# A change to a kernel

A Trainium2 kernel in raw Bass for eight cores. Each change is traced through the code before it is run; then its result is given, and at the end why.

## The inputs

From the reference program:

~~~python
D_MODEL = 1024
BATCH = 1
SEQ = 1024
DEPTH = 1
DN_HEADS = 8
DN_HEAD_DIM = 128
DN_WIDTH = DN_HEADS * DN_HEAD_DIM
DN_CONV = 4
DN_CHUNK = 64
SB_HEADS = 8
SB_HEAD_DIM = 128
SB_WIDTH = SB_HEADS * SB_HEAD_DIM
SB_BLOCK = 128
D_FF = 2816
FFN_CONV = 3
EPS = 1e-6
DN_QKV_END = 3 * DN_WIDTH
DN_A_END = DN_QKV_END + DN_HEADS
DN_B_END = DN_A_END + DN_HEADS
DN_G_END = DN_B_END + DN_WIDTH
SB_QKV_END = DN_G_END + 3 * SB_WIDTH
IN_WIDTH = SB_QKV_END + 2 * D_MODEL
SPLIT_IDX = (DN_QKV_END, DN_A_END, DN_B_END, DN_G_END, SB_QKV_END)
kernel_name = 'hybrid_gdn_stickbreak_convffn'
_drawn_inputs = setup_inputs
def setup_inputs(seed: int = 0) -> dict:
    key = jax.random.key(seed)
    ks = jax.random.split(key, 20)
    L = DEPTH
    nrm = lambda k, shape, fan_in: jax.random.normal(k, shape, jnp.float32) * (fan_in ** -0.5)
    gain = lambda k, shape: 1.0 + 0.02 * jax.random.normal(k, shape, jnp.float32)
    x = jax.random.normal(ks[0], (BATCH, SEQ, D_MODEL), jnp.float32)
    norm1_w = gain(ks[1], (L, D_MODEL))
    w_in = nrm(ks[2], (L, D_MODEL, IN_WIDTH), D_MODEL)
    dn_conv_w = nrm(ks[3], (L, DN_CONV, 3 * DN_WIDTH), DN_CONV)
    dn_A_log = jnp.log(jax.random.uniform(ks[4], (L, DN_HEADS), jnp.float32, 1.0, 16.0))
    dt = jnp.exp(jax.random.uniform(ks[5], (L, DN_HEADS), jnp.float32, np.log(1e-3), np.log(1e-1)))
    dn_dt_bias = dt + jnp.log(-jnp.expm1(-dt))
    dn_norm_w = gain(ks[6], (L, DN_HEAD_DIM))
    w_proj_dn = nrm(ks[7], (L, DN_WIDTH, D_MODEL), DN_WIDTH)
    w_proj_sb = nrm(ks[8], (L, SB_WIDTH, D_MODEL), SB_WIDTH)
    w_out = nrm(ks[9], (L, D_MODEL, D_MODEL), D_MODEL)
    norm2_w = gain(ks[10], (L, D_MODEL))
    ffn_w_up = nrm(ks[11], (L, D_MODEL, 2 * D_FF), D_MODEL)
    ffn_conv_w = nrm(ks[12], (L, FFN_CONV, 2 * D_FF), FFN_CONV)
    ffn_w_down = nrm(ks[13], (L, D_FF, D_MODEL), D_FF)
    norm_f_w = gain(ks[14], (D_MODEL,))
    return {'x': x, 'norm1_w': norm1_w, 'w_in': w_in, 'dn_conv_w': dn_conv_w,
            'dn_A_log': dn_A_log, 'dn_dt_bias': dn_dt_bias, 'dn_norm_w': dn_norm_w,
            'w_proj_dn': w_proj_dn, 'w_proj_sb': w_proj_sb, 'w_out': w_out,
            'norm2_w': norm2_w, 'ffn_w_up': ffn_w_up, 'ffn_conv_w': ffn_conv_w,
            'ffn_w_down': ffn_w_down, 'norm_f_w': norm_f_w}
def setup_inputs(seed=0):
    import zlib
    import numpy as np
    out = dict(_drawn_inputs(seed))
    spreads = {}
    factors = {'norm1_w': 3.724, 'dn_norm_w': 8.0, 'norm2_w': 12.62, 'norm_f_w': 8.264}
    for name, (base, spread) in spreads.items():
        noise = np.random.default_rng([zlib.crc32(name.encode()), seed]).standard_normal(out[name].shape)
        drawn = base * np.exp(spread * noise) if base else spread * noise
        out[name] = __import__('jax').numpy.asarray(drawn.astype(out[name].dtype))
    for name, factor in factors.items():
        out[name] = (out[name] * factor).astype(out[name].dtype)
    return out
~~~

## The kernel

This version passes the check below. Parts that the changes do not touch are left out, as marked.

~~~python
from contextlib import ExitStack
import numpy as np
import concourse.bass as bass
from concourse import mybir
P = 128
CORES = 8
F32 = mybir.dt.float32
F32R = mybir.dt.float32r
BF16 = mybir.dt.bfloat16
ALU = mybir.AluOpType
ACT = mybir.ActivationFunctionType
EPS = 1e-6
# ... lines 13 to 19 stand in the diff
OWN = P + HALO
QOWN = OWN + DN_TAPS - 1
O0 = P - HALO
# ... lines 23 to 29 stand in the diff
DN_V, DN_K, SB_V, SB_K = range(4)
DN_Q, DN_G, SB_Q = range(3)
BIG_UNITS, OWN_UNITS = 4, 3
OWN_RING = 3
def projection_parts():
    def frame(u):
        return [(u, half, k) for half in (0, 1) for k in range(8)]
# ... lines 37 to 44 stand in the diff
OWN_DONE = {u: t for (u, half, k), t in zip(PARTS, PART_SLOT) if half is None}
# ... lines 46 to 56 stand in the diff
    for n in range(8):
        pe += [f"ks{n}", f"vn{n}", f"ds{n}"]
        dve += ["s_init"] * (n == 0) + [f"r{n}"] + [f"s{n}"] * (n < 7)
        act += [f"vn{n}"]
    pe += ["ss"]
    act += ["sqo", "lno", "ero"]
    dve += ["no", "fo"]
    return numbered(pe), numbered(act), numbered(dve), numbered(pool)
D_PE, D_ACT, D_DVE, D_POOL = delta_steps()
SCANS = 4
A_PE = numbered(["v0", "v1", "z", "hz", "t1", "t0", "ht", "o"])
A_ACT = numbered(["v0", "v1", "keep1", "keep0", "beta1", "beta0", "hkeep", "hbeta", "t1", "t0", "o"])
A_DVE = numbered([f"scan{i}" for i in range(SCANS)] + [f"hscan{i}" for i in range(SCANS)] + ["ht"])
A_POOL = numbered(["a1", "a0", "ha"])
TAB_DVE = numbered(["wlow", "side", "ab", "y", "neg", "negabs", "softplus", "step", "G", "left", "nbeg"])
TAB_ACT = numbered(["whigh", "exp", "ea", "ln", "eg", "egl", "eglast", "beta"])
SILUS = numbered(["v0", "v1", "k0", "k1", "q", "g"])
CONVS = numbered([f"{name}{j}" for name in ("v0", "v1", "k0", "k1") for j in range(DN_TAPS)])
def step(h, table, name):
    return h * len(table) + table[name]
def build(nc, x_t, norm1, w_frame, w_own, w_ab, conv, a_log, dt_bias, dn_norm, w_tail, norm2,
          ffn_conv, norm_f, out):
    KB, T = x_t.shape[1], x_t.shape[2]
    D = KB * P
    TB = T // P
    FB = ffn_conv.shape[1] // 2
    SCALE = float(P) ** -0.5
    OWN_FIRST = T - OWN
    HKEYS = T - P
# ... lines 86 to 93 left out
    with whole:
        def sem(name):
            return whole.enter_context(nc.semaphore(name))
        def sb(name, shape, dt=F32, ctx=whole):
            return ctx.enter_context(nc.sbuf_tensor(name, shape, dt))
        identf, ones = sb("identf", [P, P]), sb("ones", [P, P])
# ... lines 100 to 103 left out
        rstd_rows = sb("rstd_rows", [P, T])
# ... lines 105 to 109 left out
        scratch = sb("scratch", [P, KB, T])
        xs = [scratch[:, i, :] for i in range(KB)]
        X, Y, Y2, C0, C1, dec, vb, kd = xs
        Cs, Ys = [C0, C1], [Y, Y2]
        R = sb("R", [P, T // 2])
        ck, nk, nv, sig = (sb(n, [P, T]) for n in ("ck", "nk", "nv", "sig"))
# ... lines 116 to 121 stand in the diff
        nq, eg = sb("nq", [P, 2 * P]), sb("eg", [P, 2 * P])
        cq, decT = sb("cq", [P, 2 * P]), sb("decT", [P, 2 * P])
        pre_q, sig_o = sb("pre_q", [P, QOWN]), sb("sig_o", [P, OWN])
        ng = [sb(f"ng{i}", [P, OWN]) for i in (0, 1)]
        nsq = [sb(f"nsq{i}", [P, OWN]) for i in (0, 1)]
        S, rr, vnew = sb("S", [P, P]), sb("rr", [P, P]), sb("vnew", [P, P])
        osq = sb("osq", [P, OWN])
        orow = osq
        sums, logs, rows = sb("sums", [P, 2, TB]), sb("logs", [P, 2, TB]), sb("rows", [P, 3, TB])
        inv = sb("inv", [P, TB])
        G, BETA, NBEG, EGL, EGLAST = range(5)
        tab = sb("tab", [P, HEADS, 5, TB])
        cwt = sb("cwt", [P, HEADS, 3, DN_TAPS])
# ... lines 135 to 141 stand in the diff
        z_pair = [psum[:, 2, :], psum[:, 3, :]]
        t_bank, ao_bank = psum[:, 4, :], psum[:, 5, :]
        side_bank = [t_bank, ao_bank]
        dbank = [psum[:, 6, :], psum[:, 7, :]]
        def own_bank(O, width):
            return (z_pair if O < OWN_UNITS * HEADS else gemm_bank)[O % 2][:, 0:width]
        raw_landed = [sem(f"raw_landed{i}") for i in (0, 1)]
        hi_split, lo_split = sem("hi_split"), sem("lo_split")
        gemm_halves, gemm_read = sem("gemm_halves"), sem("gemm_read")
        own_landed = [sem(f"own_landed{i}") for i in range(OWN_RING)]
        own_done, own_read = sem("own_done"), sem("own_read")
        conv_taps, q_taps = sem("conv_taps"), sem("q_taps")
        sigmoids, silus = sem("sigmoids"), sem("silus")
        delta_products, delta_act = sem("delta_products"), sem("delta_act")
        delta_vec, delta_pool = sem("delta_vec"), sem("delta_pool")
        attn_products, attn_act = sem("attn_products"), sem("attn_act")
        attn_vec, attn_pool = sem("attn_vec"), sem("attn_pool")
        gates_done, x_rstd = sem("gates_done"), sem("x_rstd")
        def chunk(n):
            return slice(n * P, (n + 1) * P)
        def halves(i):
            return slice(i * HALF, (i + 1) * HALF)
# ... lines 164 to 170 left out
        def load_unit(sp, U):
            if U >= 2:
                sp.wait_ge(hi_split, U - 1)
                sp.wait_ge(lo_split, U - 1)
            sp.dma_start(w_raw[U % 2][:, :, :], w_frame[U]).then_inc(raw_landed[U % 2], 16)
# ... lines 176 to 179 left out
        def split_hi(act, U):
            act.wait_ge(raw_landed[U % 2], 16 * (U // 2 + 1))
            if U >= 2:
                act.wait_ge(gemm_halves, 2 * U - 2)
            act.activation(w_hi[U % 2][:, :, :], w_raw[U % 2][:, :, :], ACT.Copy).then_inc(hi_split, 1)
        def split_lo(pool, U):
            pool.wait_ge(hi_split, U + 1)
            if U >= 2:
                pool.wait_ge(gemm_halves, 2 * U - 2)
            pool.tensor_tensor(w_lo[U % 2][:, :, :], w_raw[U % 2][:, :, :],
                               w_hi[U % 2][:, :, :].bitcast(F32), ALU.subtract).then_inc(lo_split, 1)
        def splits_at(h, t):
            made = []
            for u in range(BIG_UNITS):
                if head_of(h, u) is None:
                    continue
                U = unit(head_of(h, u), u) + 2
# ... lines 197 to 199 left out
        def own_products(pe, O, width, act_rows, ks=range(8)):
# ... lines 201 to 209 left out
        def first_tap(v, y, products, w, width, taps):
            v.scalar_tensor_tensor(out=y, in0=products, scalar=w[:, DN_TAPS - 1:DN_TAPS], in1=width,
                                   op0=ALU.mult, op1=ALU.mult).then_inc(taps, 1)
        def conv_tap(v, y, x, w, j, taps, value):
            v.wait_ge(taps, value - 1)
            v.scalar_tensor_tensor(out=y, in0=x, scalar=w[:, DN_TAPS - 1 - j:DN_TAPS - j], in1=y,
                                   op0=ALU.mult, op1=ALU.add).then_inc(taps, 1)
        def pe_project(pe, h, t, n1_hi, n1_lo, rows_wait=None, between=None):
            for (u, half, k), slot in zip(PARTS, PART_SLOT):
# ... lines 219 to 225 left out
                U = unit(head_of(h, u), u)
                if k == 0:
                    if half == 0:
                        pe.wait_ge(hi_split, U + 1)
                        pe.wait_ge(lo_split, U + 1)
                    if U:
                        pe.wait_ge(gemm_read, 2 * U + half - 1)
                if rows_wait is not None and U == 0:
                    rows_wait(pe, half, k)
                for j, (w, a) in enumerate(((w_hi, n1_hi), (w_hi, n1_lo), (w_lo, n1_hi))):
                    mm = pe.matmul(gemm_bank[half], w[U % 2][:, k, :], a[:, k, halves(half)],
                                   start=(k == 0 and j == 0), stop=(k == KB - 1 and j == 2))
                if k == KB - 1:
                    mm.then_inc(gemm_halves, 1)
                if between is not None:
                    between(u, KB * half + k)
        CONVOLVED = {DN_V: (nv, "v", 2), DN_K: (nk, "k", 1)}
        def act_project(act, h, t):
            for (u, half), done in HALF_DONE.items():
                if u in CONVOLVED and t == done + 5:
                    y, name, _ = CONVOLVED[u]
                    act.wait_ge(conv_taps, step(h, CONVS, f"{name}{half}3"))
                    if h or u == DN_K or half:
                        act.wait_ge(silus, silus_before(h, name, half))
                    act.activation(sig[:, halves(half)], y[:, halves(half)], ACT.Sigmoid).then_inc(sigmoids, 1)
            for u, done in OWN_DONE.items():
                O = own_unit(h, u)
                if u == DN_Q and t == Q_CONV + 4:
                    act.wait_ge(q_taps, DN_TAPS * (h + 1))
                    if h:
                        act.wait_ge(silus, step(h - 1, SILUS, "g"))
# ... lines 257 to 266 left out
        def normed(v, dst, products, width, signal):
            v.tensor_tensor(dst, products, rstd_rows[:, T - width:T], ALU.mult).then_inc(signal, 1)
        def vec_project(v, h, t):
            for (u, half), done in HALF_DONE.items():
                head = head_of(h, u)
                if t != done + 1 or head is None:
                    continue
                U = unit(head, u)
                v.wait_ge(gemm_halves, 2 * U + half + 1)
                if U == 0:
                    v.wait_ge(x_rstd, half + 1)
                if u in CONVOLVED:
                    y, name, row = CONVOLVED[u]
                    if h and half == 0:
                        v.wait_ge(*((delta_products, step(h - 1, D_PE, "v1")) if u == DN_V else
                                    (delta_act, step(h - 1, D_ACT, "ck"))))
                    first_tap(v, y[:, halves(half)], gemm_bank[half], cwt[:, h, row, :], rstd_rows[:, halves(half)],
                              conv_taps)
                    if half == 0 and (h or u == DN_K):
                        v.wait_ge(conv_taps, step(h, CONVS, "v13") if u == DN_K else step(h - 1, CONVS, "k13"))
                    dst = pre[:, DN_TAPS - 1 + half * HALF:DN_TAPS - 1 + (half + 1) * HALF]
                else:
                    if head:
                        v.wait_ge(attn_products, step(head - 1, A_PE, "v1" if u == SB_V else "hz"))
                    dst = (nsv if u == SB_V else nsk)[:, halves(half)]
                v.tensor_tensor(dst, gemm_bank[half], rstd_rows[:, halves(half)], ALU.mult).then_inc(gemm_read, 1)
            for u, done in OWN_DONE.items():
                O = own_unit(h, u)
                if t != done + 1 or h == HEADS:
                    continue
                v.wait_ge(own_done, O + 1)
                if u == DN_Q:
                    first_tap(v, nq[:, O0:2 * P], own_bank(O, QOWN)[:, DN_TAPS - 1:QOWN], cwt[:, h, 0, :],
                              rstd_rows[:, T - OWN:T], q_taps)
                    if h:
                        v.wait_ge(q_taps, DN_TAPS * h)
                    normed(v, pre_q[:, :], own_bank(O, QOWN), QOWN, own_read)
                else:
                    if h >= 2:
                        used = (delta_vec, step(h - 2, D_DVE, "no")) if u == DN_G else \
                               (attn_products, step(h - 2, A_PE, "hz"))
                        v.wait_ge(*used)
                    normed(v, (ng if u == DN_G else nsq)[h % 2][:, :], own_bank(O, OWN), OWN, own_read)
            for (u, half), first in CONV_START.items():
                y, name, row = CONVOLVED[u]
                j = t - first
                if not 1 <= j < DN_TAPS or h == HEADS:
                    continue
                if j == 1:
                    v.wait_ge(gemm_read, 2 * unit(h, u) + half + 1)
                at = DN_TAPS - 1 - j + half * HALF
                conv_tap(v, y[:, halves(half)], pre[:, at:at + HALF], cwt[:, h, row, :], j, conv_taps,
                         step(h, CONVS, f"{name}{half}{j}"))
            j = t - Q_CONV
            if 1 <= j < DN_TAPS and h < HEADS:
                if j == 1:
                    v.wait_ge(own_read, own_unit(h, DN_Q) + 1)
                conv_tap(v, nq[:, O0:2 * P], pre_q[:, DN_TAPS - 1 - j:DN_TAPS - 1 - j + OWN], cwt[:, h, 0, :], j,
                         q_taps, DN_TAPS * h + j + 1)
        def pool_project(pool, h, t):
            for (u, half), first in CONV_START.items():
                y, name, _ = CONVOLVED[u]
                if t == first + 4:
                    pool.wait_ge(sigmoids, step(h, SILUS, f"{name}{half}"))
                    pool.tensor_tensor(y[:, halves(half)], y[:, halves(half)], sig[:, halves(half)],
                                       ALU.mult).then_inc(silus, 1)
            if t == Q_CONV + 4:
                pool.wait_ge(sigmoids, step(h, SILUS, "q"))
                pool.tensor_tensor(nq[:, O0:2 * P], nq[:, O0:2 * P], sig_o[:, :], ALU.mult).then_inc(silus, 1)
            if t == G_SIG:
                pool.wait_ge(sigmoids, step(h, SILUS, "g"))
                pool.tensor_tensor(ng[h % 2][:, :], ng[h % 2][:, :], sig_o[:, :], ALU.mult).then_inc(silus, 1)
        def first(n):
            return slice(n * P // 2, (n + 1) * P // 2)
        def second(n):
            return slice(T // 2 + n * P // 2, T // 2 + (n + 1) * P // 2)
        def to_next(tile, level, r, dst):
            s = 1 << level
            if level == LEVELS - 1:
                return tile.rearrange("p (n i) -> p n i", i=s), dst.rearrange("p (n r i) -> p n r i", r=2, i=s)[:, :, r, :]
            return (tile.rearrange("p (g q i) -> p g q i", q=2, i=s),
                    dst.rearrange("p (q g r i) -> p g q r i", q=2, r=2, i=s)[:, :, :, r, :])
        def placed(n):
# ... lines 350 to 356 stand in the diff
                return (t - CHUNK_SLOT) // 3, (t - CHUNK_SLOT) % 3
            return None, None
        OWN_COLS = {TB - 2: slice(O0, P), TB - 1: slice(P, 2 * P)}
        def pe_delta(pe, h, t):
            def turn(i, bank, src):
                for q in range(4):
                    tr = pe.transpose(bank[:, chunk(q)], src[:, chunk(4 * i + q)], identf[:, :])
                tr.then_inc(delta_products, 1)
            def as_rows(bank, table, chunks):
                for q, n in enumerate(chunks):
                    tr = pe.transpose(bank[:, chunk(q)], table[:, n:n + 1].to_broadcast([P, P]), identf[:, :])
                tr.then_inc(delta_products, 1)
            if t == 0:
                pe.wait_ge(silus, step(h, SILUS, "k1"))
# ... lines 371 to 375 left out
            if t == 1:
                pe.wait_ge(silus, step(h, SILUS, "g"))
                if h:
                    pe.wait_ge(delta_vec, step(h - 1, D_DVE, "no"))
                    pe.wait_ge(delta_act, step(h - 1, D_ACT, "lno"))
                for q in (0, 1):
                    tr = pe.transpose(dbank[0][:, chunk(q)], nq[:, chunk(q)], identf[:, :])
                tr.then_inc(delta_products, 1)
            if t == 3:
                pe.wait_ge(delta_vec, step(h, D_DVE, "gk"))
# ... lines 386 to 388 left out
            if t == 5:
                pe.wait_ge(delta_vec, step(h, D_DVE, "gq"))
                as_rows(dbank[1], rows[:, 0, :], (TB - 2, TB - 1))
            if t == 6:
                for i in (0, 1):
                    pe.wait_ge(delta_act, step(h, D_ACT, f"kd{i}"))
                    turn(i, side_bank[i], nv)
            if t == 7:
                for i in (0, 1):
                    pe.wait_ge(delta_vec, step(h, D_DVE, f"D{i}"))
                    for q in range(4):
                        mm = pe.matmul(z_pair[i][:, chunk(q)], ck[:, chunk(4 * i + q)], ck[:, chunk(4 * i + q)],
                                       start=True, stop=True)
                    mm.then_inc(delta_products, 1)
            if t == 8:
                for n, cols in OWN_COLS.items():
# ... lines 405 to 422 stand in the diff
                    mm = pe.matmul(dbank[0][rows_, first(q)], Cs[level % 2][:, first(n)], y[:, second(n)], start=True, stop=True)
                mm.then_inc(delta_products, 1)
                for q in range(TB // 2):
                    tr = pe.transpose(dbank[1][:, chunk(q)], y[:, chunk(q)], identf[:, :])
                tr.then_inc(delta_products, 1)
            if part == 1:
                pe.wait_ge(delta_act, step(h, D_ACT, f"P{level}"))
                pe.wait_ge(delta_vec, step(h, D_DVE, f"X{level}"))
                for q in range(TB // 2):
                    mm = pe.matmul(dbank[1][:, chunk(q)], X[:, chunk(q)], R[:, chunk(q)], start=True, stop=True)
                mm.then_inc(delta_products, 1)
            n, part = chunk_at(t)
            if part == 0:
                pe.wait_ge(delta_vec, step(h, D_DVE, f"s{n - 1}" if n else "s_init"))
                pe.matmul(dbank[1][:, chunk(0)], ck[:, chunk(n)], S[:, :], start=True,
                          stop=True).then_inc(delta_products, 1)
            if part == 1:
                pe.wait_ge(delta_vec, step(h, D_DVE, f"r{n}"))
                if n == 0:
                    pe.wait_ge(delta_act, step(h, D_ACT, f"K{LEVELS - 1}"))
                pe.matmul(dbank[1][:, chunk(1)], Y[:, chunk(n)], rr[:, :], start=True,
                          stop=True).then_inc(delta_products, 1)
            if part == 2:
                pe.wait_ge(delta_act, step(h, D_ACT, f"vn{n}"))
# ... lines 447 to 452 left out
                mm.then_inc(delta_products, 1)
            if t == NORM_SLOT + 1:
                pe.wait_ge(delta_act, step(h, D_ACT, "sqo"))
                pe.matmul(dbank[1][:, 0:OWN], ones[:, :], osq[:, :], start=True,
                          stop=True).then_inc(delta_products, 1)
        def act_delta(act, h, t):
# ... lines 459 to 462 left out
            if t == 0:
                act.wait_ge(delta_products, step(h, D_PE, "k1"))
                for n in range(TB):
                    last = out(X[:, chunk(n)], side_bank[n // 4][:, chunk(n % 4)], ACT.Square, accum_out=sums[:, 1, n:n + 1])
                last.then_inc(delta_act, 1)
                act.wait_ge(delta_act, step(h, D_ACT, "sqk"))
                out(logs[:, 1, :], sums[:, 1, :], ACT.Ln, bias=eps[:, :]).then_inc(delta_act, 1)
            if t == 1:
                act.wait_ge(delta_products, step(h, D_PE, "q"))
                for n in (0, 1):
                    last = out(eg[:, chunk(n)], dbank[0][:, chunk(n)], ACT.Square, accum_out=sums[:, 0, n:n + 1])
# ... lines 474 to 478 left out
            if t == 3:
                out(ck[:, :], nk[:, :]).then_inc(delta_act, 1)
                act.wait_ge(delta_vec, step(h, D_DVE, "nb"))
                for i in (0, 1):
                    for q in range(4):
                        n = 4 * i + q
                        last = out(kd[:, chunk(n)], side_bank[i][:, chunk(q)], scale=col(EGL, n))
# ... lines 486 to 491 left out
            if t == 6:
                act.wait_ge(delta_vec, step(h, D_DVE, "T"))
                out(decT[:, O0:2 * P], decT[:, O0:2 * P], ACT.Exp).then_inc(delta_act, 1)
                for i in (0, 1):
                    act.wait_ge(delta_products, step(h, D_PE, f"v{i}"))
                    for q in range(4):
                        n = 4 * i + q
                        last = out(vb[:, chunk(n)], side_bank[i][:, chunk(q)], scale=col(BETA, n))
                    last.then_inc(delta_act, 1)
            level, part = level_at(t)
            if part == 0:
                act.wait_ge(delta_products, step(h, D_PE, f"P{level}"))
                for g in (0, 1):
                    rows_ = placed(g)[0]
                    last = out(R[rows_, :].rearrange("p (q g i) -> p q g i", g=2, i=P // 2)[:, :, g, :],
# ... lines 507 to 510 left out
            n, part = chunk_at(t)
# ... lines 512 to 517 left out
            if t == NORM_SLOT + 1:
# ... lines 519 to 521 left out
                out(orow[:, :], orow[:, :], ACT.Exp, scale=-0.5).then_inc(delta_act, 1)
        def vec_delta(v, h, t):
            def col(table, n):
                return tab[:, h, table, n:n + 1]
            def with_norm(row, log, factor, chunks):
                v.scalar_tensor_tensor(out=rows[:, row, chunks], in0=log, scalar=factor,
                                       in1=tab[:, h, G, chunks], op0=ALU.mult, op1=ALU.add).then_inc(delta_vec, 1)
            if t == 1:
                v.wait_ge(delta_act, step(h, D_ACT, "lnk"))
                with_norm(1, logs[:, 1, :], 0.5, slice(0, TB))
                with_norm(2, logs[:, 1, :], -0.5, slice(0, TB))
            if t == 2:
                v.wait_ge(delta_act, step(h, D_ACT, "lnq"))
                with_norm(0, logs[:, 0, 0:2], -0.5, slice(TB - 2, TB))
                v.wait_ge(delta_act, step(h, D_ACT, "rk"))
                v.tensor_tensor(tab[:, h, NBEG:EGL + 1, :], tab[:, h, NBEG:EGL + 1, :],
                                inv[:, :].unsqueeze(1).to_broadcast([P, 2, TB]), ALU.mult).then_inc(delta_vec, 1)
            if t == 3:
                for i in (0, 1):
                    v.wait_ge(delta_products, step(h, D_PE, f"gk{i}"))
                    if i == 0:
                        v.wait_ge(delta_vec, step(h, D_DVE, "gc"))
                    for q in range(4):
                        n = 4 * i + q
                        last = v.scalar_tensor_tensor(out=dec[:, chunk(n)], in0=z_pair[i][:, chunk(q)],
                                                      scalar=rows[:, 2, n:n + 1], in1=pos_mask[:, :],
                                                      op0=ALU.subtract, op1=ALU.max)
                    last.then_inc(delta_vec, 1)
            if t == 5:
                v.wait_ge(delta_act, step(h, D_ACT, "eg"))
                for n, cols in OWN_COLS.items():
                    last = v.scalar_tensor_tensor(out=decT[:, cols], in0=dbank[1][:, cols], scalar=rows[:, 1, n:n + 1],
                                                  in1=neg_mask[:, P - (cols.stop - cols.start):P],
                                                  op0=ALU.subtract, op1=ALU.min)
                last.then_inc(delta_vec, 1)
            if t == 8:
                v.wait_ge(delta_act, step(h, D_ACT, "eD"))
                for i in (0, 1):
                    v.wait_ge(delta_products, step(h, D_PE, f"kk{i}"))
                    for q in range(4):
                        n = 4 * i + q
                        last = v.scalar_tensor_tensor(out=dec[:, chunk(n)], in0=z_pair[i][:, chunk(q)], scalar=col(BETA, n),
                                                      in1=dec[:, chunk(n)], op0=ALU.mult, op1=ALU.mult)
                    last.then_inc(delta_vec, 1)
            if t == 9:
                v.wait_ge(delta_act, step(h, D_ACT, "eT"))
                v.wait_ge(delta_products, step(h, D_PE, "qk"))
# ... lines 569 to 582 stand in the diff
                v.tensor_copy(X[:, 0:T // 2], dbank[1]).then_inc(delta_vec, 1)
            if part == 1:
                v.wait_ge(delta_products, step(h, D_PE, f"Y{level}"))
                change, there = to_next(dbank[1], level, 1, Ys[level % 2])
                old, _ = to_next(Ys[(level - 1) % 2][:, T // 2:T], level, 1, Ys[level % 2])
                v.tensor_tensor(there, old, change, ALU.subtract).then_inc(delta_vec, 1)
            n, part = chunk_at(t)
            if part == 0:
                if n == 0:
                    v.memset(S[:, :], 0.0).then_inc(delta_vec, 1)
                v.wait_ge(delta_products, step(h, D_PE, f"ks{n}"))
                v.scalar_tensor_tensor(out=rr[:, :], in0=dbank[1][:, chunk(0)], scalar=col(NBEG, n),
                                       in1=vb[:, chunk(n)], op0=ALU.mult, op1=ALU.add).then_inc(delta_vec, 1)
            if part == 2 and n < TB - 1:
                v.wait_ge(delta_products, step(h, D_PE, f"ds{n}"))
                v.scalar_tensor_tensor(out=S[:, :], in0=S[:, :], scalar=col(EGLAST, n),
                                       in1=dbank[1][:, chunk(2)], op0=ALU.mult, op1=ALU.add).then_inc(delta_vec, 1)
            if t == NORM_SLOT + 1:
                v.wait_ge(delta_act, step(h, D_ACT, "sqo"))
                v.scalar_tensor_tensor(out=o_dn[:, h, :], in0=dbank[0][:, O0:2 * P], scalar=dnw[:, :],
                                       in1=ng[h % 2][:, :], op0=ALU.mult, op1=ALU.mult).then_inc(delta_vec, 1)
                v.wait_ge(delta_vec, step(h, D_DVE, "no"))
# ... lines 605 to 629 stand in the diff
        def pe_attn(pe, h, t):
            if t == V_SLOT:
                pe.wait_ge(gemm_read, 2 * unit(h, SB_V) + 2)
                pe.wait_ge(delta_vec, step(h, D_DVE, "L1"))
                for i in (0, 1):
                    for q in range(4):
                        tr = pe.transpose(z_pair[i][:, chunk(q)], nsv[:, chunk(4 * i + q)], identf[:, :])
                    tr.then_inc(attn_products, 1)
            if t == Z_SLOT:
                pe.wait_ge(gemm_read, 2 * unit(h, SB_K) + 2)
                pe.wait_ge(attn_act, step(h, A_ACT, "v1"))
# ... lines 641 to 725 left out
        LAST_SLOTS = HALF_DONE[SB_K, 1] + 2
# ... lines 727 to 729 left out
        with frame_ctx:
# ... lines 731 to 757 left out
            with nc.Block() as block:
                @block.sync
                def _(sp):
# ... lines 761 to 774 left out
                    sp.dma_start(x_own[:, :, :], x_t[:, :, OWN_FIRST:T]).then_inc(x_own_in, 16)
# ... lines 776 to 787 left out
                def _(pool):
                    count = [0]
                    def done(ins):
                        count[0] += 1
                        ins.then_inc(masks, 1)
                        pool.wait_ge(masks, count[0])
# ... lines 794 to 798 left out
                    done(g.affine_select(out=identf[:, :], in_=identf[:, :], compare_op=ALU.not_equal,
                                         fill=1.0, base=0, pattern=[[-1, P]], channel_multiplier=1))
                    def row_squares(half):
                        for k in range(1, KB, 2):
# ... lines 803 to 805 left out
                            pool.tensor_tensor(squares(k), xs[k][:, halves(half)], xs[k][:, halves(half)],
                                               ALU.mult).then_inc(x_sq_pool, 1)
# ... lines 808 to 810 left out
                    done(g.affine_select(out=tri[:, :], in_=ones[:, :], compare_op=ALU.is_ge,
                                         fill=0.0, base=0, pattern=[[1, P]], channel_multiplier=-1))
                    done(g.memset(pos_mask[:, :], 0.0))
                    done(g.affine_select(out=pos_mask[:, :], in_=pos_mask[:, :], compare_op=ALU.is_gt,
                                         fill=BIG, base=0, pattern=[[-1, P]], channel_multiplier=1))
                    done(g.memset(neg_mask[:, :], 0.0))
                    done(g.affine_select(out=neg_mask[:, :], in_=neg_mask[:, :], compare_op=ALU.is_ge,
                                         fill=-BIG, base=0, pattern=[[1, P]], channel_multiplier=-1))
                    done(g.tensor_copy(identb[:, :], identf[:, :]))
# ... lines 820 to 828 stand in the diff
                                             pattern=[[0, nb], [-1, 2 * s]], channel_multiplier=0))
                        done(g.affine_select(out=m, in_=m, compare_op=ALU.is_ge, fill=0.0, base=-s,
# ... lines 831 to 836 stand in the diff
                                pool_delta(pool, h, t)
                                pool_attn(pool, h, t)
                            if h < HEADS - 1:
                                pool_project(pool, h + 1, t)
                            for U in splits_at(h + 1, t):
                                split_lo(pool, U)
                @block.tensor
                def _(pe):
                    pe.wait_ge(masks, 5)
                    def sum_squares(half, k):
# ... lines 847 to 850 left out
                        pe.matmul(dbank[half], ones[:, :], squares(k), start=(k == 0), stop=(k == KB - 1)).then_inc(x_ss, 1)
# ... lines 852 to 912 left out
                def _(act):
# ... lines 914 to 977 left out
                def _(v):
# ... lines 979 to 1052 left out
        with tail_ctx:
# ... lines 1054 to 1090 left out
            mixed, scaled, sq_done, sq_summed = sem("mixed"), sem("scaled"), sem("sq_done"), sem("sq_summed")
# ... lines 1092 to 1096 left out
            def gate_steps(t):
                steps, slots = GATES * KB, MERGE_SLOT - LAST_SLOTS
                first, last = (max(0, min(steps, steps * (u - LAST_SLOTS) // slots)) for u in (t, t + 1))
# ... lines 1100 to 1112 left out
            with nc.Block() as block:
                @block.sync
                def _(sp):
# ... lines 1116 to 1138 left out
                def _(pool):
# ... lines 1140 to 1152 left out
                def _(pe):
# ... lines 1154 to 1174 left out
                    for t in range(LAST_SLOTS, SLOTS):
# ... lines 1176 to 1182 left out
                        m, part = merge_part(t)
# ... lines 1184 to 1213 left out
                def _(act):
# ... lines 1215 to 1244 left out
                def _(v):
# ... lines 1246 to 1252 left out
                    for t in range(LAST_SLOTS, SLOTS):
# ... lines 1254 to 1258 left out
                        m, part = merge_part(t - 1)
# ... lines 1260 to 1306 left out
def kernel(**inputs):
# ... lines 1308 to 1311 left out
    tokens, width = x.shape
    weights = layout(a)
    in_maps = []
    for core in range(CORES):
# ... lines 1316 to 1327 left out
    for core in range(CORES):
        y[0, core * P:(core + 1) * P] = np.asarray(results.results[core]["out"])
    return y
def layout(a):
# ... lines 1332 to 1337 left out
    width, dn = HEADS * P, 3 * HEADS * P
# ... lines 1339 to 1366 left out
~~~

## The check

Each version is built for the chip and then run in the instruction-level simulator with its race detector on. The run must end, and the outputs must be finite and agree with the reference within bounds. A version can fail by a data race, a semaphore race, a deadlock, NaN or inf, wrong values, a read of memory that it has not written, or a refusal by the build. The simulator fills memory that was never written with NaN and refuses most reads of bytes that still belong to an earlier tile.

## Change 1, to the kernel above

~~~diff
--- before.py
+++ after.py
@@ -13,7 +13,8 @@
 BIG = 1e30
 HEADS = 8
 HALF = 512
-LEVELS = 7
+BASE = 8
+FIRST_LEVEL, LEVELS = 3, 7
 FFN_TAPS = 3
 DN_TAPS = 4
 HALO = FFN_TAPS - 1
@@ -23,7 +24,7 @@
 def numbered(names):
     return {name: i + 1 for i, name in enumerate(names)}
 LEVEL_SLOT = 12
-CHUNK_SLOT = LEVEL_SLOT + 2 * (LEVELS - 1)
+CHUNK_SLOT = LEVEL_SLOT + 2 * (LEVELS - FIRST_LEVEL)
 NORM_SLOT = CHUNK_SLOT + 3 * 8
 SLOTS = NORM_SLOT + 2
 Z_SLOT = CHUNK_SLOT
@@ -37,8 +38,8 @@
     return (frame(SB_K) + frame(DN_V) + frame(DN_K)
             + [(DN_Q, None, None), (DN_G, None, None), (SB_Q, None, None)] + frame(SB_V))
 PARTS = projection_parts()
-PARTS_IN_SLOT = [4, 3, 4, 1, 1, 1, 0, 1, 0, 2, 2, 2,
-                 1, 2, 2, 2, 2, 2, 2, 2, 2, 2, 2, 0,
+PARTS_IN_SLOT = [4, 3, 4, 1, 1, 1, 0, 1, 0, 4, 4, 5,
+                 2, 2, 2, 2, 2, 2, 2, 0,
                  1, 1, 1, 1, 1, 1, 1, 1, 1, 1, 1, 1, 1, 1, 1, 1, 1, 1, 1, 1, 1, 1, 1, 1, 1, 0]
 PART_SLOT = [t for t, parts in enumerate(PARTS_IN_SLOT) for _ in range(parts)]
 HALF_DONE = {(u, half): t for (u, half, k), t in zip(PARTS, PART_SLOT) if k == 7}
@@ -46,11 +47,14 @@
 CONV_START = {(u, half): HALF_DONE[u, half] + 1 for u in (DN_V, DN_K) for half in (0, 1)}
 Q_CONV = max(OWN_DONE[DN_Q] + 1, CONV_START[DN_K, 1] + DN_TAPS)
 def delta_steps():
-    pe = ["k0", "k1", "q", "gk0", "gk1", "gq", "v0", "v1", "kk0", "kk1", "qk", "y0", "y1"]
+    pe = ["k0", "k1", "q", "gk0", "gk1", "gq", "v0", "v1", "kk0", "kk1", "qk"]
     act = ["sqk", "lnk", "sqq", "lnq", "rk", "ck", "kd0", "kd1", "eg", "eD", "eT", "vb0", "vb1"]
-    dve = ["gk", "gc", "gq", "nb", "D0", "D1", "T", "L0", "L1", "at", "cq", "y0", "y1"]
-    pool = [f"C{level}" for level in range(LEVELS)]
-    for level in range(1, LEVELS):
+    dve = ["gk", "gc", "gq", "nb", "D0", "D1", "T", "L0", "L1", "at", "cq", "turned", "blocks", "U"]
+    pool = [f"C{level}" for level in range(FIRST_LEVEL, LEVELS)]
+    for j in range(BASE - 1, 0, -1):
+        dve += [f"row{j}", f"part{j}"] * (j < BASE - 1) + [f"base{j}"]
+    dve += ["y"]
+    for level in range(FIRST_LEVEL, LEVELS):
         pe += [f"P{level}", f"X{level}", f"Y{level}"]
         act += [f"P{level}", f"K{level}"]
         dve += [f"X{level}", f"Y{level}"]
@@ -116,6 +120,8 @@
         pre = sb("pre", [P, DN_TAPS - 1 + T])
         nsk, nsv = sb("nsk", [P, T]), sb("nsv", [P, T])
         sv = sb("sv", [P, TB, P])
+        quads, picked = X[:, 0:256], X[:, 256:512]
+        coef, inverse, pivot, scaled = (X[:, HALF + 64 * i:HALF + 64 * (i + 1)] for i in range(4))
         keep, beta = C1, X
         aT = sb("aT", [P, TB, OWN])
         hkeep, hbeta = C0[0:HALO, 0:HKEYS], Y2[0:HALO, 0:HKEYS]
@@ -135,7 +141,9 @@
         dnw = sb("dnw", [P, 1])
         tri, pos_mask, neg_mask = sb("tri", [P, P]), sb("pos_mask", [P, P]), sb("neg_mask", [P, P])
         z_mask = sb("z_mask", [P, P], BF16)
-        level_mask = sb("level_mask", [P, LEVELS, P], BF16)
+        level_mask = sb("level_mask", [P, LEVELS - FIRST_LEVEL, P], BF16)
+        base_diag = sb("base_diag", [P, TB * BASE])
+        own_block, own_of_quad = sb("own_block", [P, P // BASE]), sb("own_of_quad", [P, 4, BASE])
         psum = whole.enter_context(nc.psum_tensor("psum", [P, 8, HALF], F32))
         gemm_bank = [psum[:, 0, :], psum[:, 1, :]]
         z_bank = psum[:, 2:4, :].rearrange("p b n -> p (b n)")
@@ -350,7 +358,7 @@
             return slice(n % 2 * P // 2, (n % 2 + 1) * P // 2), n // 2
         def level_at(t):
             if LEVEL_SLOT <= t < CHUNK_SLOT:
-                return 1 + (t - LEVEL_SLOT) // 2, (t - LEVEL_SLOT) % 2
+                return FIRST_LEVEL + (t - LEVEL_SLOT) // 2, (t - LEVEL_SLOT) % 2
             return None, None
         def chunk_at(t):
             if CHUNK_SLOT <= t < NORM_SLOT:
@@ -405,18 +413,15 @@
                     mm = pe.matmul(dbank[0][:, 2 * P + cols.start:2 * P + cols.stop], ck[:, chunk(n)], nq[:, cols],
                                    start=True, stop=True)
                 mm.then_inc(delta_products, 1)
-            if t == 11:
-                pe.wait_ge(delta_vec, step(h, D_DVE, "at"))
-                pe.wait_ge(delta_act, step(h, D_ACT, "eg"))
-                pe.wait_ge(delta_pool, step(h, D_POOL, "C0"))
-                for i in (0, 1):
-                    turn(i, dbank[i], C0)
             level, part = level_at(t)
             if part == 0:
-                pe.wait_ge(delta_vec, step(h, D_DVE, f"Y{level - 1}" if level > 1 else "y1"))
+                pe.wait_ge(delta_vec, step(h, D_DVE, f"Y{level - 1}" if level > FIRST_LEVEL else "y"))
                 pe.wait_ge(delta_pool, step(h, D_POOL, f"C{level}"))
-                if level > 1:
+                if level > FIRST_LEVEL:
                     pe.wait_ge(delta_act, step(h, D_ACT, f"K{level - 1}"))
+                else:
+                    pe.wait_ge(delta_vec, step(h, D_DVE, "at"))
+                    pe.wait_ge(delta_act, step(h, D_ACT, "eg"))
                 y = Ys[(level - 1) % 2]
                 for n in range(TB):
                     rows_, q = placed(n)
@@ -569,14 +574,47 @@
                 v.tensor_tensor(decT[:, O0:2 * P], dbank[0][:, 2 * P + O0:4 * P], decT[:, O0:2 * P],
                                 ALU.mult).then_inc(delta_vec, 1)
                 v.tensor_tensor(cq[:, O0:2 * P], nq[:, O0:2 * P], eg[:, O0:2 * P], ALU.mult).then_inc(delta_vec, 1)
-            if t == 11:
-                for i in (0, 1):
-                    v.wait_ge(delta_products, step(h, D_PE, f"y{i}"))
-                    v.tensor_tensor(Y.rearrange("p (r n b s) -> p n b r s", r=2, n=TB, s=2)[:, 4 * i:4 * i + 4],
-                                    identf[:, :].rearrange("p (b r s) -> p b r s", r=2, s=2).unsqueeze(1)
-                                    .to_broadcast([P, TB // 2, P // 4, 2, 2]),
-                                    dbank[i].rearrange("p (n b r s) -> p n b r s", n=TB // 2, r=2, s=2),
-                                    ALU.subtract).then_inc(delta_vec, 1)
+            def blocks(tile):
+                return tile.rearrange("p (n c) -> p n c", n=TB)
+            def eliminate(j):
+                lanes = [b * BASE + j for b in range(4) for _ in range(BASE)]
+                v.wait_ge(delta_vec, step(h, D_DVE, f"base{j + 1}"))
+                v.stream_shuffle(pivot, inverse, lanes).then_inc(delta_vec, 1)
+                v.wait_ge(delta_vec, step(h, D_DVE, f"row{j}"))
+                v.tensor_tensor(blocks(scaled), blocks(pivot), blocks(coef)[:, :, j:j + 1].to_broadcast([P, TB, BASE]),
+                                ALU.mult).then_inc(delta_vec, 1)
+                v.wait_ge(delta_vec, step(h, D_DVE, f"part{j}"))
+                v.tensor_tensor(inverse, inverse, scaled, ALU.subtract).then_inc(delta_vec, 1)
+            if t == 9:
+                v.tensor_copy(inverse, base_diag[:, :])
+                v.wait_ge(delta_vec, step(h, D_DVE, "L1"))
+                for g in range(4):
+                    quad = slice(32 * g, 32 * (g + 1))
+                    last = v.transpose(quads[quad, :], dec[quad, :].rearrange("p (n g c) -> p n g c", n=TB, g=4)[:, :, g, :])
+                last.then_inc(delta_vec, 1)
+                v.wait_ge(delta_vec, step(h, D_DVE, "turned"))
+                v.tensor_tensor(picked.rearrange("p (n b c) -> p n b c", n=TB, b=4),
+                                quads.rearrange("p (n b c) -> p n b c", n=TB, b=4),
+                                own_of_quad[:, :, :].unsqueeze(1).to_broadcast([P, TB, 4, BASE]), ALU.mult).then_inc(delta_vec, 1)
+                v.wait_ge(delta_vec, step(h, D_DVE, "blocks"))
+                v.tensor_reduce(blocks(coef), picked.rearrange("p (n b c) -> p n c b", n=TB, b=4), mybir.AxisListType.X,
+                                ALU.add).then_inc(delta_vec, 1)
+                v.wait_ge(delta_vec, step(h, D_DVE, "U"))
+                v.tensor_tensor(blocks(inverse)[:, :, BASE - 1], blocks(inverse)[:, :, BASE - 1], blocks(coef)[:, :, BASE - 1],
+                                ALU.subtract).then_inc(delta_vec, 1)
+                for j in range(BASE - 2, 3, -1):
+                    eliminate(j)
+            if t == 10:
+                for j in range(3, 0, -1):
+                    eliminate(j)
+                v.wait_ge(delta_vec, step(h, D_DVE, "base1"))
+                for r in (0, 1):
+                    last = v.tensor_tensor(
+                        Y[:, halves(r)].rearrange("p (n b c) -> p n b c", n=TB, c=BASE),
+                        blocks(inverse).unsqueeze(2).to_broadcast([P, TB, P // (2 * BASE), BASE]),
+                        own_block[:, :].rearrange("p (b r) -> p r b", r=2)[:, r].unsqueeze(1).unsqueeze(3)
+                        .to_broadcast([P, TB, P // (2 * BASE), BASE]), ALU.mult)
+                last.then_inc(delta_vec, 1)
             level, part = level_at(t)
             if part == 0:
                 v.wait_ge(delta_products, step(h, D_PE, f"X{level}"))
@@ -605,25 +643,18 @@
                 v.wait_ge(delta_act, step(h, D_ACT, "ero"))
                 v.tensor_tensor(o_dn[:, h, :], o_dn[:, h, :], orow[:, :], ALU.mult).then_inc(delta_vec, 1)
         def pool_delta(pool, h, t):
-            slot = [8, 8, 11] + [LEVEL_SLOT + 2 * n - 5 for n in range(3, LEVELS)]
-            for level in [n for n in range(LEVELS) if slot[n] == t]:
-                if level == 0:
+            slot = {3: 8, 4: 8, 5: LEVEL_SLOT + 1, 6: LEVEL_SLOT + 3}
+            for level in [n for n in slot if slot[n] == t]:
+                if level == 3:
                     pool.wait_ge(delta_vec, step(h, D_DVE, "L1"))
-                elif level == 2:
-                    pool.wait_ge(delta_products, step(h, D_PE, "y1"))
-                elif level > 2:
+                elif level > 4:
                     pool.wait_ge(delta_products, step(h, D_PE, f"P{level - 2}"))
-                if level == 0:
-                    pool.tensor_tensor(C0.rearrange("p (n c) -> p n c", n=TB), dec.rearrange("p (n c) -> p n c", n=TB),
-                                       level_mask[:, 0, :].unsqueeze(1).to_broadcast([P, TB, P]),
-                                       ALU.mult).then_inc(delta_pool, 1)
-                else:
-                    nb = P >> (level + 1)
-                    mask = (level_mask[:, level, :].rearrange("p (b r s) -> p b r s", b=nb, r=2)[:, :, 0, :]
-                            .unsqueeze(1).to_broadcast([P, TB, nb, 1 << level]))
-                    pool.tensor_tensor(Cs[level % 2][:, 0:T // 2].rearrange("p (n b s) -> p n b s", n=TB, b=nb),
-                                       dec.rearrange("p (n b r s) -> p n b r s", n=TB, b=nb, r=2)[:, :, :, 0, :],
-                                       mask, ALU.mult).then_inc(delta_pool, 1)
+                nb = P >> (level + 1)
+                mask = (level_mask[:, level - FIRST_LEVEL, :].rearrange("p (b r s) -> p b r s", b=nb, r=2)[:, :, 0, :]
+                        .unsqueeze(1).to_broadcast([P, TB, nb, 1 << level]))
+                pool.tensor_tensor(Cs[level % 2][:, 0:T // 2].rearrange("p (n b s) -> p n b s", n=TB, b=nb),
+                                   dec.rearrange("p (n b r s) -> p n b r s", n=TB, b=nb, r=2)[:, :, :, 0, :],
+                                   mask, ALU.mult).then_inc(delta_pool, 1)
         SHARES_TURN = {1: Z_SLOT + 5, 0: Z_SLOT + 7}
         HALO_SLOT = Z_SLOT + 5
         V_SLOT = LEVEL_SLOT + 1
@@ -820,9 +851,9 @@
                     done(g.memset(z_mask[:, :], 0.0))
                     done(g.affine_select(out=z_mask[:, :], in_=z_mask[:, :], compare_op=ALU.is_gt,
                                          fill=-BIG, base=0, pattern=[[-1, P]], channel_multiplier=1))
-                    for level in range(LEVELS):
+                    for level in range(FIRST_LEVEL, LEVELS):
                         s = 1 << level
-                        m = level_mask[:, level, :].rearrange("p (b r) -> p b r", r=2 * s)
+                        m = level_mask[:, level - FIRST_LEVEL, :].rearrange("p (b r) -> p b r", r=2 * s)
                         nb = P // (2 * s)
                         one = ones[:, :].rearrange("p (b r) -> p b r", r=2 * s)
                         done(g.affine_select(out=m, in_=one, compare_op=ALU.is_ge, fill=0.0, base=s - 1,
@@ -831,6 +862,20 @@
                                              pattern=[[-2 * s, nb], [0, 2 * s]], channel_multiplier=1))
                         done(g.affine_select(out=m, in_=m, compare_op=ALU.is_ge, fill=0.0, base=2 * s - 1,
                                              pattern=[[2 * s, nb], [0, 2 * s]], channel_multiplier=-1))
+                    done(g.affine_select(out=own_block[:, :], in_=ones[:, 0:P // BASE], compare_op=ALU.is_ge, fill=0.0,
+                                         base=0, pattern=[[-BASE, P // BASE]], channel_multiplier=1))
+                    done(g.affine_select(out=own_block[:, :], in_=own_block[:, :], compare_op=ALU.is_ge, fill=0.0,
+                                         base=BASE - 1, pattern=[[BASE, P // BASE]], channel_multiplier=-1))
+                    of_quad = own_of_quad[:, :, 0]
+                    done(g.tensor_tensor(of_quad, own_block[:, 0:4], own_block[:, 4:8], ALU.add))
+                    for q in (2, 3):
+                        done(g.tensor_tensor(of_quad, of_quad, own_block[:, 4 * q:4 * q + 4], ALU.add))
+                    done(g.tensor_copy(own_of_quad[:, :, 1:BASE], own_of_quad[:, :, 0:1].to_broadcast([P, 4, BASE - 1])))
+                    done(g.tensor_tensor(base_diag[:, :], identf[:, 0:64], identf[:, 64:128], ALU.add))
+                    for width in (32, 16, 8):
+                        done(g.tensor_tensor(base_diag[:, 0:width], base_diag[:, 0:width], base_diag[:, width:2 * width], ALU.add))
+                    done(g.tensor_copy(base_diag[:, BASE:TB * BASE].rearrange("p (n c) -> p n c", c=BASE),
+                                       base_diag[:, 0:BASE].unsqueeze(1).to_broadcast([P, TB - 1, BASE])))
                     for h in range(-1, HEADS):
                         for t in range(first_slots(h)):
                             if h >= 0:
~~~

### Trace

1. The hunks in diff order.
- Constants: `LEVELS = 7` stays and `FIRST_LEVEL = 3`, `BASE = 8` are added. `CHUNK_SLOT` goes from 24 to 12+2*4 = 20, `NORM_SLOT` to 44, `SLOTS` to 46.
- `PARTS_IN_SLOT`: slots 9 to 11 carry 4, 4, 5 parts. The level part has eight entries. `HALF_DONE`, `CONV_START`, `OWN_DONE` and `Q_CONV` derive from it.
- `delta_steps`: PE loses y0, y1. DVE gains turned, blocks, U, base/row/part and y. Pool starts at C3.
- Buffers: six views in `X`, smaller `level_mask`, new `base_diag`, `own_block`, `own_of_quad`.
- `level_at` and `pe_delta`: the t == 11 turn goes, and level 3 waits on "y", "at", "eg".
- `vec_delta`: an 8x8 elimination at t = 9 and 10 writes `Y`.
- `pool_delta`: new slots and only the half-width C form.
- Setup: Pool builds the new masks.

2. Totals of the schedule. `projection_parts` gives 4*16+3 = 67 parts. The new list sums to 28 (slots 0-11) + 14 (12-19) + 25 (20-45) = 67 over 46 entries, which equals `SLOTS`. Cumulative counts: slot 8: 15; 9: 19; 10: 23; 11: 28; 12: 30; 13: 32; 17: 40; 18: 42; 25: 48. The totals close.

3. Completion slots. SB_K half 1 ends with the 16th part, slot 9 as before, so `LAST_SLOTS` remains 11. DN_V half 0 ends with the 24th part: slot 11, since slot 10 stops at 23. DN_V half 1 ends with the 32nd: slot 13. DN_K halves end at slots 17 and 25. In the old list DN_V ended at 13 and 17, and DN_K at 21 and 29. Most moved by four, but DN_V half 0 moved by only two, so its halves are now two slots apart instead of four.

4. Does a two-slot gap fit the tap counter? `CONVS` is numbered v00, v01, v02, v03, v10, ..., so v03 is 4 and v10 is 5. The first tap is issued at `t == done + 1`, and taps j = 1..3 at `j = t - first`. In `vec_project` the `HALF_DONE` loop comes before the `CONV_START` loop. For h = 0:
- t = 12: v00, `conv_taps` to 1.
- t = 13: v01 waits for 1, count to 2.
- t = 14: `first_tap` for half 1 (v10) increments first, count to 3. Then v02 with value 3 waits for 2, count to 4.
- t = 15: v03 has value 4, and `v.wait_ge(taps, value - 1)` waits for 3. Count 3 is v10. v02 is the fourth increment. After v03 the count is 5, then v11 waits for 5.
The old trip was v00 at 14, v01 at 15, v02 at 16, v03 at 17, v10 at 18, which matched the numbering.

5. What does v03 lose? `conv_tap` has `in1=y` and `out=y`, with y = `nv[:, 0:512]` for both v02 and v03. v03 reads what v02 wrote, and its wait can be met before v02 completes. The Trainium skill ("VectorE: DVE Perf Modes") says the DRAIN does not make a same-engine read-after-write safe without a semaphore. Delta work might sit between the slots for later heads, but the projection of head 0 runs in the h = -1 pass, where no delta belongs to a head.

6. Does another engine use the wrong count too? `act_project` at t = done+5 = 16 for DN_V half 0 does `act.wait_ge(conv_taps, step(h, CONVS, "v03"))`, that is 4. Count 4 is v02. The sigmoid then reads `y[:, halves(half)]` = nv[0:512] while v03, the fifth increment, may still be writing it. For h = 0, u = DN_V, half = 0 the extra condition `h or u == DN_K or half` is false, so no silus wait covers it. Nothing else printed in that branch orders ACT after v03. Later heads add 16 to each number and repeat the same shift. This is an unordered write against a read in SBUF.

7. Does the counter block anyone? From v11 on the totals agree: v11 waits for 5 (v00, v01, v10, v02, v03), and v12 and v13 follow at t = 16 and 17. DN_K starts at 18 and 26, eight apart. The sum per head is 16, and each tap's wait has enough increments ahead of it on the DVE's own queue, so no tap wait is unreachable. No hang follows from it.

8. The new delta numbering. DVE order at t = 9: at, cq, turned, blocks, U, base7, then row/part/base for 6, 5, 4; at t = 10 for 3, 2, 1, then y. The list built by `range(BASE - 1, 0, -1)` is the same. The uncounted copy into `inverse` is ahead of the transposes on the strict FIFO queue, and the wait on "turned" comes before its first reader. This closes.

9. The `X` views. quads 0:256, picked 256:512, coef 512:576, inverse 576:640, pivot 640:704, scaled 704:768 are disjoint and within 1024. ACT's Square writes to X precede "lnk", which the DVE waits for at t = 1. `X` is next written at level 3, in 0:512, after its readers were waited for by "blocks" and "U". This closes.

10. The arithmetic. Each transpose takes 32 partitions and 32-column blocks, in quadrant order g. The shuffle list has 4*8 = 32 lanes, broadcasting row j of each block of eight. With coef[i, j] = L[j, i], starting from the identity and subtracting coef column j times row j for j = 7 down to 1 gives the inverse of the upper unit block. Row j is final when used. j = 7 needs only column 7, because row 7 is a unit row. `Y` receives even blocks in 0:512 and odd ones in 512:1024, each 8*8*8 = 512, which is the (r n b s) form level 3 reads. `base_diag` folds 64, 32, 16, 8 to p mod 8.

11. PE, Pool and space. Level 3 reads `Ys[0]` = Y and `Cs[1]`; waits "y", "C3", "at" and "eg" replace those of the removed turn. C5 overwrites C1 after P3, and C6 overwrites C0 after P4. `level_mask` loses 768 bytes per partition and the new masks take 256+64+128 = 448. Level 6 leaves its result in Y, as the chunk products expect. The DVE has no wait of its own for the new masks: Pool's silu products come after the mask setup, PE waits for `silus` at t = 0, ACT for PE's "k1", and the DVE for "lnk" at t = 1.

12. Weighing. The elimination traces clean. The part schedule does not: v10 is counted between v01 and v02, so v03's self-wait and ACT's sigmoid wait both come one increment short. The first is met at t = 15 of the first projection, before any delta level. The same-queue increments keep one order, so the fault is unprotected data in `nv` rather than an ambiguous semaphore count. The forecast is a data race reported on `nv`.

Verdict before the run: it fails with a data race (chance of passing: 4 in 100).

### Result

The version failed with a data race.

~~~text
RaceCondition: Single-core race (core 0)
READ(nv) without proper synchronization with prior op WRITE(nv) which is DVE instruction #30, but this READ is only synchronized with DVE instructions through #28.
Prior Instruction I-5479 : DVE TensorScalarPtr wait:S[conv_taps]>=2 out=[dt.float32@nv_set:[[1024, 128], [1, 512]]] in=[dt.float32@pre_set+1:[[1027, 128], [1, 512]], dt.float32@cwt_set+9:[[96, 128], [1, 1]], dt.float32@nv_set:[[1024, 128], [1, 512]]] op0=AluOpType.mult reverse0=False op1=AluOpType.add reverse1=False apply_transpose=False is_tensor_scalar_addr=False is_scalar_tensor_tensor=True is_tensor_tensor_scan=False negate_second_output=False  update:S[conv_taps]++1
Current Instruction I-5482 : DVE TensorScalarPtr wait:S[conv_taps]>=3 out=[dt.float32@nv_set:[[1024, 128], [1, 512]]] in=[dt.float32@pre_set:[[1027, 128], [1, 512]], dt.float32@cwt_set+8:[[96, 128], [1, 1]], dt.float32@nv_set:[[1024, 128], [1, 512]]] op0=AluOpType.mult reverse0=False op1=AluOpType.add reverse1=False apply_transpose=False is_tensor_scalar_addr=False is_scalar_tensor_tensor=True is_tensor_tensor_scan=False negate_second_output=False  update:S[conv_taps]++1
~~~

## Trying a fix

Steps 4 to 6 found it: I-5479 is v02 (`conv_taps>=2`), and I-5482 is v03, whose `conv_taps>=3` is met by v10. `CONVS` must number taps in issue order. Renumbering there keeps the new schedule and also mends ACT's wait for v03, now count 5.

~~~diff
--- before.py
+++ after.py
@@ -76,5 +76,6 @@
 TAB_ACT = numbered(["whigh", "exp", "ea", "ln", "eg", "egl", "eglast", "beta"])
 SILUS = numbered(["v0", "v1", "k0", "k1", "q", "g"])
-CONVS = numbered([f"{name}{j}" for name in ("v0", "v1", "k0", "k1") for j in range(DN_TAPS)])
+CONVS = numbered(["v00", "v01", "v10", "v02", "v03", "v11", "v12", "v13"]
+                 + [f"{name}{j}" for name in ("k0", "k1") for j in range(DN_TAPS)])
 def step(h, table, name):
     return h * len(table) + table[name]
~~~

v02 now waits for 3, v03 for 4 and v11 for 5, so each follows the increments it needs. The sigmoid waits for v03 at 5; v13 stays 8 and the total 16. The halves of `pre` read by v02 and v03 do not overlap the part written for half 1. What remains is a second fault in the elimination or in left-out waits, hidden by the early stop. Chance of passing: 82 in 100.

The patched version passed the check.

The run confirms that the renumbered `CONVS` removes the race and that the new schedule and elimination pass the check; the patched version was not run on a chip. The patch cures the fault. The eight-by-eight elimination and the shorter level phase both stay, and the one table also corrects ACT's wait. v02 now also waits for v10, which stands ahead of it on the same queue. The table now holds for this issue order alone.

## Why change 1 failed

The deciding rule comes from the Trainium skill ("VectorE: DVE Perf Modes"): the DRAIN does not make a same-engine read-after-write on VectorE safe, so v03 needs a wait that cannot be met before v02 completes. Before the change, the four-slot gap kept all four taps of half 0 ahead of v10. Whether this full-width pair reads stale on a chip was not run. At ACT's early sigmoid wait, ACT could read while v03 writes, which a chip would not prevent.

The trace in hindsight. The forecast was right, by the reported cause. Steps 3 to 5 decided it, and they hold on a recount; so do the 67 parts over 46 slots of step 2.

Step 6's second fault, ACT's wait for 4, is not named by the message; the patched version corrects it through the same table.

The patched version keeps the elimination, masks and slots, so what steps 8 to 11 conclude passes the check. Step 9 left unexamined that `beta` is also `X`; the pass settles this in the simulator. Step 11 took the DVE's order after the new masks from the waits on `silus`, "k1" and "lnk", and the pass covers that order too.

To carry over. When a schedule change moves work that shares one counting semaphore, recompute the issue order of all its increments and compare it with the numbering table that the waits use. A gap shorter than the four-tap chain let the other half's first tap meet the wait.
